# A change to a kernel

A Trainium2 kernel in raw Bass. Each change is traced through the code before it is run; then its result is given, and at the end why.

## The inputs

From the reference program:

~~~python
D_MODEL = 2048
BATCH = 1
SEQ = 256
DEPTH = 2
HEAD_DIM = 128
DN_HEADS = 6
DN_CONV = 4
DN_CHUNK = 64
POOL_WINDOWS = (2, 4, 8, 16)
POOL_GROUPS = 4
POOL_GROUP_DIM = 128
SWA_HEADS = 6
SWA_KV_HEADS = 2
SWA_WINDOW = 128
SWA_BLOCK = 128
ROPE_THETA = 10000.0
D_FF = 5632
FFN_CONV = 3
NORM_EPS = 1e-6
DN_W = DN_HEADS * HEAD_DIM
POOL_W = POOL_GROUPS * POOL_GROUP_DIM
SWA_W = SWA_HEADS * HEAD_DIM
SWA_KV_W = SWA_KV_HEADS * HEAD_DIM
MIX_W = DN_W + POOL_W + SWA_W
IN_SIZES = (3 * DN_W, DN_W, DN_HEADS, DN_HEADS, POOL_W, SWA_W, SWA_KV_W, SWA_KV_W)
IN_W = int(sum(IN_SIZES))
IN_OFFSETS = tuple(int(v) for v in np.cumsum(IN_SIZES)[:-1])
kernel_name = "hybrid_parallel_heads_deltanet_pool_swa"
_drawn_inputs = setup_inputs
def setup_inputs(seed: int = 0) -> dict:
    key = jax.random.key(seed)
    ks = jax.random.split(key, 24)
    f32 = jnp.float32
    def nrm(k, shape, scale):
        return jax.random.normal(k, shape, f32) * scale
    def gain(k, shape):
        return 1.0 + 0.02 * jax.random.normal(k, shape, f32)
    x = jax.random.normal(ks[0], (BATCH, SEQ, D_MODEL), f32)
    offs = jax.random.randint(ks[1], (BATCH, 1), 0, 1024)
    positions = (offs + jnp.arange(SEQ)[None, :]).astype(jnp.int32)
    dt = jnp.exp(jax.random.uniform(ks[2], (DEPTH, DN_HEADS), f32, math.log(1e-3), math.log(1e-1)))
    return {
        "x": x,
        "positions": positions,
        "norm_mix_pre": gain(ks[3], (DEPTH, D_MODEL)),
        "w_in": nrm(ks[4], (DEPTH, D_MODEL, IN_W), D_MODEL ** -0.5),
        "dn_conv_w": nrm(ks[5], (DEPTH, DN_CONV, 3 * DN_W), DN_CONV ** -0.5),
        "dn_a_log": jnp.log(jax.random.uniform(ks[6], (DEPTH, DN_HEADS), f32, 1.0, 16.0)),
        "dn_dt_bias": dt + jnp.log(-jnp.expm1(-dt)),
        "dn_norm_w": gain(ks[7], (DEPTH, HEAD_DIM)),
        "pool_w": nrm(ks[8], (DEPTH, POOL_GROUPS, POOL_GROUP_DIM, POOL_GROUP_DIM), POOL_GROUP_DIM ** -0.5),
        "pool_scale": gain(ks[9], (DEPTH, POOL_W)),
        "swa_sinks": nrm(ks[10], (DEPTH, SWA_HEADS), 1.0),
        "w_out": nrm(ks[11], (DEPTH, MIX_W, D_MODEL), MIX_W ** -0.5),
        "norm_mix_post": gain(ks[12], (DEPTH, D_MODEL)),
        "norm_ffn_pre": gain(ks[13], (DEPTH, D_MODEL)),
        "ffn_w_up": nrm(ks[14], (DEPTH, D_MODEL, 2 * D_FF), D_MODEL ** -0.5),
        "ffn_conv_w": nrm(ks[15], (DEPTH, FFN_CONV, 2 * D_FF), FFN_CONV ** -0.5),
        "ffn_conv_b": nrm(ks[16], (DEPTH, 2 * D_FF), 0.01),
        "ffn_w_down": nrm(ks[17], (DEPTH, D_FF, D_MODEL), D_FF ** -0.5),
        "norm_ffn_post": gain(ks[18], (DEPTH, D_MODEL)),
    }
def setup_inputs(seed=0):
    import zlib
    import numpy as np
    out = dict(_drawn_inputs(seed))
    spreads = {}
    factors = {'dn_norm_w': 3.948, 'pool_scale': 3.342, 'ffn_conv_b': 4.825, 'norm_ffn_post': 3.385}
    for name, (base, spread) in spreads.items():
        noise = np.random.default_rng([zlib.crc32(name.encode()), seed]).standard_normal(out[name].shape)
        drawn = base * np.exp(spread * noise) if base else spread * noise
        out[name] = jnp.asarray(drawn.astype(out[name].dtype))
    for name, factor in factors.items():
        out[name] = (out[name] * factor).astype(out[name].dtype)
    return out
~~~

## The kernel

This version passes the check below. Parts that the changes do not touch are left out, as marked.

~~~python
from contextlib import ExitStack
import concourse.bass as bass
import itertools
import numpy as np
from concourse import mybir
F32 = mybir.dt.float32
F32R = mybir.dt.float32r
I32 = mybir.dt.int32
ALU = mybir.AluOpType
ACT = mybir.ActivationFunctionType
AX = mybir.AxisListType
P = 128
D = 2048
T = 256
# ... lines 15 to 19 left out
DN_TILES = 3 * DN_H
DN_TAPS = 4
CH = 64
# ... lines 23 to 47 left out
HEAD = [(COL_SK, 40), (COL_SV, 42), (COL_SQ, 0), (COL_SQ + 256, 2), (COL_SQ + 512, 4)]
# ... lines 49 to 64 left out
TURNED = tuple([(a, 0), (b, 0)] + [(bank, n) for bank in rest for n in range(2)]
# ... lines 66 to 68 left out
FILL_FULL = dict(turned=8, normed=2, products=2, n_turned=1, residual=(1, 1, 1, 1, 1), step=(1, 1, 1, 1, 2), uw=2,
                 states=(0.5, 0.5, 0.5, 0.5), steps=(0.5, 0.5, 0.5), out=2.5, end=0)
FILL_LAST = dict(turned=7, normed=2, products=2, n_turned=1, residual=(1, 1, 1, 1, 1), step=(1, 1, 1, 1, 1), uw=2,
# ... lines 72 to 74 left out
R_PRE, R_FFN, R_DNC, R_PS = 0, KT, 2 * KT, 2 * KT + DN_TAPS * DN_TILES
R_DNW = R_PS + NPOOL
R_ONE = R_DNW + 1
R_FC = R_ONE
R_FB = R_FC + FFN_TAPS * 2 * FT
R_ALL = R_FB + 2 * FT
FROWS = R_ALL - R_ONE
# ... lines 82 to 91 stand in the diff
    same = (i // CH) == (j // CH)
# ... lines 93 to 99 stand in the diff
    c[:, C_SWA + P:C_SWA + 2 * P] = np.where(j > i, 0, far)
    c[:, C_SWA + 2 * P:C_SWA + 3 * P] = np.where(j <= i, 0, far)
    for g, w in enumerate(WINDOWS):
        c[:, C_COR + 16 * g:C_COR + 16 * (g + 1)] = w / np.minimum(np.arange(16) + 1, w)
    freq = (1.0 / np.float32(10000.0) ** (np.arange(0, HD, 2, dtype=np.float32) / np.float32(HD))).astype(np.float32)
    c[:, C_INVF] = np.concatenate([freq, freq])
    c[:, C_SGN] = np.where(np.arange(P) < HD // 2, 1, -1)
    return c
def trunk(nc, a, out):
    with ExitStack() as ctx:
# ... lines 110 to 112 left out
        def sem(name):
            if name not in used:
                used[name] = ctx.enter_context(nc.semaphore(name))
            return used[name]
# ... lines 117 to 128 left out
        scr = sb("scratch", [P, 18, 512])
        const = sb("const", [P, C_ALL])
# ... lines 131 to 140 left out
        vec = sb("vec", [P, 11, 4])
        soft = sb("soft", [P, 4, REP, 2])
        mhalf = sb("mhalf", [P, 16])
        inv_rms = sb("inv_rms", [P, T])
        scaled = sb("scaled", [P, 2, 2, T])
        gate_half = scaled[:, 0, 0, :]
        ps = ctx.enter_context(nc.psum_tensor("ps", [P, 8, 512], F32))
# ... lines 148 to 154 stand in the diff
        w_post = scr[:, 8:12, :]
        squares = scr[:, 12:16, :]
        y_ab = scr[:, 16:18, :].rearrange("p a (b n) -> p a b n", b=2)
        half = scr[:, 0:2, :].rearrange("p a (b n) -> p a b n", b=2)
        summed = scr[:, 2:4, :].rearrange("p a (b n) -> p a b n", b=2)
        (q_s, k_s, v_s, z_s, attn, _, _, kbeg, kdec, vb, pw, resid, u_m, e1, e2, vs, gb, eg_row) = (
            scr[:, i, :] for i in range(18))
        inv, o_m, low_m = v_s, e1, e1
# ... lines 163 to 171 stand in the diff
            return flat_scr.rearrange("p (h b n) -> p h b n", h=2, n=CH)[:, :, 0:3:2, :]
        def halves(ap):
            return ap.rearrange("p (m c n) -> p m c n", m=4, c=2)
        def state_bank(c):
            return 2 if c else 6
        rope_x, roped = scr[:, 0:2, :].rearrange("p a (b n) -> p (a b) n", n=T), scr[:, 2:4, :].rearrange("p a (b n) -> p (a b) n", n=T)
# ... lines 178 to 184 left out
        def mats(ap):
            return ap.rearrange("p (m n) -> p m n", m=4)
        def over(vec4):
            return vec4.unsqueeze(2).broadcast_to([P, 4, P])
# ... lines 189 to 196 left out
        def at(l):
            return slice(l, l + 1)
# ... lines 199 to 211 left out
        def hold(eng, s, value):
            eng.wait_ge(s, value)
            eng.sem_inc(sem("passed"), 1)
# ... lines 215 to 236 left out
        def gates_act(act, l):
# ... lines 238 to 242 left out
            act.activation(heads_all[:, l, 0, :], heads_all[:, l, 0, :], ACT.Exp)
            act.drain()
            act.activation(gtmp[:, 1], gtmp[:, 1], ACT.Ln, bias=1.0).then_inc(sem("gate_ln"), 1)
        def decays_act(act, l):
            act.wait_ge(sem("gate_sums"), l + 1)
            act.activation(gate[:, 3], gate[:, 1], ACT.Exp)
            act.activation(gate[:, 4], gtmp[:, 3], ACT.Exp)
            act.activation(gate[:, 5:7].rearrange("p v h t -> p (v h t)"), ps[:, 7, 24:48],
                           ACT.Exp).then_inc(sem("gate_exp"), 1)
        def swa_act(act, l, kv, more, last, begin):
            v = l * SWA_KV + kv + 1
            act.wait_ge(sem("v_turned"), v)
            act.activation(v_tok, ps[:, 2, 0:T], ACT.Copy).then_inc(sem("v_tok_ready"), 1)
# ... lines 256 to 258 left out
            for i in range(REP):
                for b in range(2):
                    pr = prob[:, i, 0:P] if b == 0 else prob[:, i, P:3 * P]
                    act.activation(pr, pr, ACT.Exp, bias=soft[:, 1, i, b:b + 1],
                                   accum_out=soft[:, 3, i, b:b + 1])
            act.activation(soft[:, 2], soft[:, 2], ACT.Exp).then_inc(sem("exps_done"), 1)
            more(1, 2, 3)
            act.wait_ge(sem("p_turned"), v)
            for i in range(REP):
                ins = act.activation(prob_t[:, i, :], ps[:, 5 + i, 0:3 * P], ACT.Copy)
# ... lines 269 to 274 left out
        def pool_act(act, l):
            act.wait_ge(sem("pool_mixed"), l + 1)
            for g in range(NPOOL):
                ins = act.activation(act_t[:, T_POOL + g, :], ps[:, 3 + 3 * (g // 2), (g % 2) * T:(g % 2 + 1) * T],
                                     ACT.Copy, scale=par_all[:, l, R_PS + g:R_PS + g + 1])
            ins.then_inc(sem("pool_out"), 1)
        def silu_qkv(act, l, g, ahead=0, parts=(0, 1, 2)):
            bufs = ((0, T_QKV), (1, T_QKV + DN_H), (2, T_QKV + 2 * DN_H))
            hold(act, sem("dn_tapped"), l * 9 + 3 * g + (3 * ahead + parts[-1] + 1))
# ... lines 284 to 287 left out
        def delta_act(act, l, g, more, begin, ahead, last=False):
# ... lines 289 to 291 left out
            act.activation(e2, ps[:, 3, :], ACT.Square).then_inc(sem("k_squared"), 1)
            for c in range(2):
                act.activation(halves(e1)[:, :, 1 - c, :], halves(q_s)[:, :, c, :],
                               ACT.Square).then_inc(sem("q_squared"), 1)
            act.wait_ge(sem("delta_out"), v)
            hold(act, sem("evacuated"), l * A_PAIRS + 4 * g + (P_GROUP + 4 + 2))
            act.activation(z_s, act_t[:, bass.ds(2 * g + T_Z, 2), :].rearrange("p a n -> p (a n)"),
                           ACT.Silu).then_inc(sem("dn_silued"), 1)
            act.preload_act_table_set("exp_and_others")
# ... lines 301 to 316 stand in the diff
            begin(1)
            more(11)
            act.wait_ge(sem("uw_done"), v)
            act.activation(u_m, ps[:, 5, :], ACT.Copy).then_inc(sem("u_copied"), 1)
            if not last:
                act.preload_act_table_set("silu_and_others")
            act.wait_ge(sem("attn_ready"), v)
# ... lines 324 to 328 left out
            for c in range(2):
                r = slice(CH * (1 - c), CH * (2 - c))
                act.activation(e2[r, :], ps[r, state_bank(c), :], ACT.Square).then_inc(sem("o_squared"), 1)
            for c in range(2):
                r = slice(CH * (1 - c), CH * (2 - c))
                act.activation(o_m[r, :], ps[r, state_bank(c), :], ACT.Copy).then_inc(sem("o_copied"), 1)
            more(14, 15)
        def gate_x_dve(dve, l):
            dve.drain()
            dve.tensor_tensor(gtmp[:, 0], ba[:, :, DN_H:NBA].rearrange("p t h -> p h t"),
                              heads_all[:, l, 1, :].unsqueeze(2).broadcast_to([P, DN_H, TT]), ALU.add)
            dve.drain().then_inc(sem("gate_x"), 1)
        def gates_dve(dve, l):
# ... lines 342 to 344 left out
            dve.tensor_scalar(gtmp[:, 2], gtmp[:, 2], 1.0, None, ALU.add)
            dve.drain()
            dve.tensor_tensor(gtmp[:, 0], gtmp[:, 0], gtmp[:, 1], ALU.add)
            dve.reciprocal(gate[:, 2], gtmp[:, 2])
            dve.drain()
            dve.scalar_tensor_tensor(gate[:, 0], gtmp[:, 0], -1.0,
                                     heads_all[:, l, 0, :].unsqueeze(2).broadcast_to([P, DN_H, TT]), ALU.mult, ALU.mult)
            dve.drain().then_inc(sem("gate_g_ready"), 1)
        def decays_dve(dve, l):
# ... lines 354 to 356 left out
            dve.tensor_tensor(gtmp[:, 3].rearrange("p h t -> p (h t)"), ps[:, 7, 12:24],
                              gate[:, 1].rearrange("p h t -> p (h t)"), ALU.subtract)
            dve.drain().then_inc(sem("gate_sums"), 1)
        def rope_dve(dve, l, kv):
# ... lines 361 to 363 left out
            for src, c0, n in ((q3, 0, 3), (k1, 3, 1)):
                for to, of in ((0, 64), (64, 0)):
                    dve.tensor_tensor(rope_x[to:to + 64, c0:c0 + n, :], src[of:of + 64],
                                      sin_t[of:of + 64, :].unsqueeze(1).broadcast_to([64, n, T]), ALU.mult)
                dve.tensor_tensor(roped[:, c0:c0 + n, :], src, cos_t[:].unsqueeze(1).broadcast_to([P, n, T]),
                                  ALU.mult)
            dve.drain()
            dve.tensor_tensor(roped, roped, rope_x, ALU.add).then_inc(sem("roped"), 1)
        def swa_dve(dve, l, kv, more, finish, taps):
# ... lines 373 to 381 left out
            sinks = heads_all[:, l, 2, 3 * kv:3 * kv + 3].unsqueeze(2).broadcast_to([P, REP, 2])
# ... lines 383 to 385 left out
            dve.tensor_tensor(soft[:, 2], sinks, soft[:, 0], ALU.subtract)
# ... lines 387 to 390 left out
            dve.tensor_tensor(soft[:, 3], soft[:, 3], soft[:, 2], ALU.add)
# ... lines 392 to 394 left out
            for b, sl in ((0, slice(0, P)), (1, slice(P, 3 * P))):
                n = P * (b + 1)
                dve.tensor_tensor(prob[:, :, sl], prob[:, :, sl],
                                  soft[:, 3, :, b].unsqueeze(2).broadcast_to([P, REP, n]), ALU.mult)
# ... lines 399 to 411 left out
        def delta_dve(dve, l, g, more, finish, taps, windowed=None, second=3):
# ... lines 413 to 417 left out
            G, GC, BETA, EG, KD = (gate_g[:, i, :] for i in range(5))
            dve.tensor_copy(mats(gb), over(G)).then_inc(sem("g_spread"), 1)
            dve.wait_ge(sem("k_squared"), v)
            dve.tensor_reduce(vec[:, 1, :], mats(e2), AX.X, ALU.add)
            dve.tensor_tensor(vec[:, 6, :], BETA, EG, ALU.mult)
            dve.drain()
            dve.tensor_scalar(vec[:, 1, :], vec[:, 1, :], EPS, None, ALU.add)
            dve.drain().then_inc(sem("k_ms"), 1)
            more(0)
            dve.tensor_tensor(mats(kdec), mats(ps[:, 3, :]), over(KD), ALU.mult)
            dve.wait_ge(sem("k_rs"), v)
            dve.tensor_tensor(vec[:, 2, :], vec[:, 3, :], vec[:, 3, :], ALU.mult)
            dve.tensor_tensor(vec[:, 7, :], BETA, vec[:, 3, :], ALU.mult)
            dve.drain()
            dve.tensor_tensor(vec[:, 6, :], vec[:, 6, :], vec[:, 2, :], ALU.mult)
            dve.scalar_tensor_tensor(vec[:, 10, :], BETA, -1.0, vec[:, 2, :], ALU.mult, ALU.mult)
            dve.drain()
            dve.tensor_tensor(mats(kbeg), mats(ps[:, 3, :]), over(vec[:, 6, :]), ALU.mult)
            dve.wait_ge(sem("kv_turned"), 2 * v)
            dve.tensor_tensor(mats(vb), mats(ps[:, 4, :]), over(vec[:, 7, :]), ALU.mult)
# ... lines 438 to 465 stand in the diff
                more(4 + k)
# ... lines 467 to 480 stand in the diff
            taps(1)
            dve.memset(state, 0.0)
            more(10)
            dve.wait_ge(sem("w_done"), v)
            for c in range(2):
                dve.tensor_copy(w_of[:, :, c, :], halves(ps[:, W_BANKS[c], :])[:, :, c, :])
# ... lines 487 to 489 left out
            for n in range(4):
                t, c = n // 2, n % 2
                for h in range(2):
                    m, b = 2 * h + t, c ^ h
                    r = slice(CH * b, CH * (b + 1))
                    dve.wait_ge(sem("ws_done"), 8 * v - 7 + 2 * n + h)
                    dve.tensor_tensor(v_new[r, h * P:(h + 1) * P], mats(u_m)[r, m, :],
                                      mats(ps[r, state_bank(b), :])[:, m, :],
                                      ALU.subtract).then_inc(sem("v_new_ready"), 1)
# ... lines 499 to 504 left out
                if n < 3:
                    for h in range(2):
                        dve.wait_ge(sem("state_add"), 6 * v - 5 + 2 * n + h)
                        sh = state[:, h * P:(h + 1) * P]
                        dve.scalar_tensor_tensor(sh, sh, gate_g[:, 5 + (c ^ h), 2 * h + t:2 * h + t + 1],
                                                 ps[:, 3 + 4 * h, 0:P], ALU.mult,
                                                 ALU.add).then_inc(sem("state_ready"), 1)
# ... lines 512 to 516 left out
            dve.tensor_reduce(vec[:, 8, :], mats(e2), AX.X, ALU.add)
            dve.drain()
            dve.scalar_tensor_tensor(vec[:, 8, :], vec[:, 8, :], 1.0 / HD, vec[:, 4, :], ALU.mult, ALU.add)
# ... lines 520 to 523 left out
            dve.tensor_tensor(mats(o_m), mats(o_m), over(vec[:, 9, :]), ALU.mult).then_inc(sem("o_ready"), 1)
# ... lines 525 to 535 left out
        def gates_pe(pe, l):
            pe.wait_ge(sem("gate_g_ready"), l + 1)
            gm = gate[:, 0].rearrange("p h t -> p (h t)")
            chunk0, chunk1 = (block[:, CH * c:CH * c + 1].broadcast_to([P, P]) for c in range(2))
            for i, w in enumerate((upper, block, chunk0, chunk1)):
                ins = pe.matmul(ps[:, 7, 12 * i:12 * (i + 1)], w, gm, start=True, stop=True)
            ins.then_inc(sem("gate_summed"), 1)
        def swa_pe(pe, l, kv, more):
# ... lines 544 to 546 left out
            for t in range(TT):
                ins = pe.transpose(ps[:, 2, t * P:(t + 1) * P], act_t[:, T_SV + kv, t * P:(t + 1) * P], ident)
# ... lines 549 to 555 left out
            if kv == 0:
                hold(pe, sem("gate_exp"), l + 1)
            pe.wait_ge(sem("p_ready"), v)
            for i in range(REP):
                for b in range(3):
                    ins = pe.transpose(ps[:, 5 + i, b * P:(b + 1) * P], prob[:, i, b * P:(b + 1) * P], ident)
# ... lines 562 to 565 left out
            for i in range(REP):
                bank, c = 3 + i // 2, (i % 2) * T
                pt = prob_t[:, i, :]
                pe.matmul(ps[:, bank, c:c + P], v_tok[:, 0:P], pt[:, 0:P], start=i != 1, stop=True,
                          skip_group_check=True)
                pe.matmul(ps[:, bank, c + P:c + T], v_tok[:, 0:P], pt[:, P:2 * P], start=False, stop=False,
                          skip_group_check=True)
                ins = pe.matmul(ps[:, bank, c + P:c + T], v_tok[:, P:T], pt[:, 2 * P:3 * P], start=False,
                                stop=True, skip_group_check=True)
# ... lines 575 to 583 left out
        def delta_pe(pe, l, g, more, fill, tail=None, begin=False):
            def four(bank, w, r):
                w, r = mats(w), mats(r)
                for m in range(4):
                    ins = pe.matmul(ps[:, bank, m * P:(m + 1) * P], w[:, m, :], r[:, m, :], start=True, stop=True)
                return ins
            def diagonal(bank, w, r):
# ... lines 591 to 597 stand in the diff
                for m in range(4):
                    for c in range(2):
# ... lines 600 to 610 stand in the diff
                    ins = pe.transpose(ps[:, bank, m * P:(m + 1) * P], mats(src)[:, m, :], ident)
                return ins
            v = l * NG + g + 1
            def turn_kv(v):
                for i, src in enumerate((k_s, v_s)):
                    pe.wait_ge(sem("dn_silued"), 4 * v - 2 + i)
                    turn(3 + i, src).then_inc(sem("kv_turned"), 1)
            if begin:
                turn_kv(v)
# ... lines 620 to 648 stand in the diff
                for c in range(2):
                    r = slice(CH * c, CH * (c + 1))
                    ins = pe.matmul(ps[r, 5, m * P:(m + 1) * P], chunk(inv, c)[:, m, :], vb[r, m * P:(m + 1) * P],
                                    start=m == 0, stop=True, skip_group_check=True)
            ins.then_inc(sem("uw_done"), 1)
            more(fill["uw"])
            for n in range(4):
                t, c = n // 2, n % 2
                def rows_of(h):
                    return slice(CH * (c ^ h), CH * ((c ^ h) + 1))
                for h in range(2):
                    m, b = 2 * h + t, c ^ h
                    pe.wait_ge(sem("state_ready"), 8 * v - 7 + 2 * n + h)
                    pe.matmul(ps[:, state_bank(b), m * P:(m + 1) * P],
                              wq[:, m, 2 * b:2 * b + 2, :].rearrange("p c n -> p (c n)"),
                              state[:, h * P:(h + 1) * P], start=True, stop=False,
                              skip_group_check=True).then_inc(sem("ws_done"), 1)
                more(fill["states"][n])
                hold(pe, sem("v_new_ready"), 8 * v - 7 + 2 * n + 1)
                if n < 3:
                    for h in range(2):
                        m = 2 * h + t
                        pe.matmul(ps[:, 3 + 4 * h, 0:P], kdec[rows_of(h), m * P:(m + 1) * P],
                                  v_new[rows_of(h), h * P:(h + 1) * P],
# ... lines 673 to 680 stand in the diff
                    ins.then_inc(sem("o_done"), 1)
                if n < 3:
                    more(fill["steps"][n])
            more(fill["out"])
            pe.wait_ge(sem("o_copied"), 2 * v)
            if tail is None:
# ... lines 687 to 690 left out
            turn(7, o_m).then_inc(sem("o_turned"), 1)
            more(fill["end"])
        def param_loads(l):
# ... lines 694 to 702 left out
            rest = [(rows2[p0:p0 + r1 - r0, l, b, :], src[l, r0:r1, :])
                    for src, r0, r1, b, p0 in ((fc, 0, 128, 0, 0), (fc, 128, 256, 1, 0),
                                               (fc, 256, 264, 2, 0), (fb, 0, 88, 2, 8))]
            rest += [(heads_all[:, l, i, :], a[name][at(l), :].broadcast_to([P, DN_H]))
# ... lines 707 to 709 left out
        def _(sp):
# ... lines 711 to 714 left out
            def first_pair(s):
                dst, src = raw_a[:, 1, 4 * s:4 * s + 4, :], w_in[0, :, 4 * s:4 * s + 4, HEAD[0][0]:HEAD[0][0] + 256]
                if s < 3:
                    sp.dma_start(dst, src).then_inc(sem(f"first_in{s}"), 16)
                else:
                    sp.dma_start(dst, src).then_inc(landed[1], 16)
# ... lines 721 to 723 left out
            def pair(l, q, j, dst, src):
                sp.wait_ge(lo_done, l * SUBS + 8 * j + (4 * q if q < 3 else 4 * q + 4))
                sp.dma_start(dst, src).then_inc(landed[slot(l, q)], 16)
# ... lines 727 to 732 left out
            def post_weights(l, name):
                sp.dma_start(w_post.rearrange("p a n -> p (a n)"),
                             a[name][at(l), :].broadcast_to([P, D])).then_inc(sem("post_w_in"), 16)
            for l in range(DEPTH):
                sp.wait_ge(sem("mixed"), l + 1)
                if l == 0:
# ... lines 739 to 741 left out
                    sp.dma_start(const[:, C_U:C_ALL], a["consts"][:, C_U:C_ALL]).then_inc(sem("const_in"), 16)
                    sp.dma_start(scr[:, 0, 0:T].bitcast(I32),
                                 a["positions"].broadcast_to([P, T])).then_inc(sem("pos_in"), 16)
# ... lines 745 to 788 left out
        def _(pool):
            pool.memset(mhalf[:], -0.5).then_inc(sem("mhalf_set"), 1)
            pool.wait_ge(sem("mhalf_set"), 1)
            def root(dst, src, n, of, value, done):
                pool.wait_ge(sem(of), value)
                pool.tensor_tensor(dst, src, mhalf[:, 0:n], ALU.pow).then_inc(sem(done), 1)
# ... lines 795 to 798 left out
            def windows(l):
                hold(pool, sem("evacuated"), l * A_PAIRS + (N_IN + 2))
                hold(pool, sem("uw_done"), NG * l + NG)
# ... lines 802 to 806 left out
                for i in range(1, NPOOL):
                    src, dst = win[i % 2], win[(i + 1) % 2]
# ... lines 809 to 828 left out
        def _(act):
# ... lines 830 to 832 left out
            def hi_part(l, q, j, s):
# ... lines 834 to 837 left out
                act.activation(w_hi[:, own(q, s), :], raw_part(l, q, s), ACT.Copy).then_inc(hi_done, 1)
# ... lines 839 to 844 left out
            def gate_hi(l):
                act.wait_ge(sem("gates_in"), 16 * l)
                act.activation(gw_hi, gw_k, ACT.Copy).then_inc(hi_done, 4)
            def pre_norm(l, f, col, blocks=range(8), sums=True):
                later = {1: (0, 0), 2: (0, 1), 3: (0, 2), 4: (0, 3), 5: (1, 0), 6: (1, 1)}
                for b in blocks:
                    for k in (2 * b, 2 * b + 1):
                        if k < 2 or k % 2 == 0:
                            act.wait_ge(sem("h_turned"), turned_count(l, f, k))
                        act.activation(h_hi[:, k, :], turned(f, k), ACT.Copy,
                                       scale=par_all[:, l, col + k:col + k + 1]).then_inc(sem("h_hi_done"), 1)
# ... lines 856 to 860 left out
            def post_norm(l, f, hi_next):
                q_last = P_DOWN + N_DOWN - 1 if f else P_OUT + N_OUT - 1
                def square(t, c):
# ... lines 864 to 869 left out
                    bank = bank_of(f, t, c)
# ... lines 871 to 882 left out
            def x_hi(l, q, j, k, subs=None):
                act.wait_ge(sub_used, l * SUBS + 8 * j + (4 * q if subs is None else subs + 4))
                act.activation(h_hi[:, 2 * (q % 2):2 * (q % 2) + 2, :], act_t[:, bass.ds(k, 2), :],
                               ACT.Copy).then_inc(sem("x_hi_done"), 1)
            def out_x_hi(l, xp):
                act.activation(h_hi[:, 2 * xp:2 * xp + 2, :], act_t[:, OUT_TILES[xp]:OUT_TILES[xp] + 2, :],
                               ACT.Copy).then_inc(sem("x_hi_done"), 1)
# ... lines 890 to 894 left out
            act.dma_start(const[:, 0:C_U], a["consts"][:, 0:C_U]).then_inc(sem("ident_in"), 16)
# ... lines 896 to 898 left out
            for l in range(DEPTH):
                if l == 0:
                    for s in range(4):
# ... lines 902 to 905 left out
                        act.activation(w_hi[:, own(1, s), :], raw[:, 1, s * 1024:(s + 1) * 1024],
                                       ACT.Copy).then_inc(hi_done, 1)
# ... lines 908 to 911 left out
                    act.activation(gw_hi, gw_k, ACT.Copy).then_inc(sem("first_gw_hi"), 1)
# ... lines 913 to 917 left out
                for q in range(2, P_GROUP + 1):
                    hi(l, q)
                    if q == 2:
                        act.wait_ge(sub_used, sub_count(l, 0))
                        act.activation(gate_half[0:N2, :], ps[0:N2, GATE_BANK, T:2 * T],
                                       ACT.Copy).then_inc(sem("gate_half"), 1)
                    if l == 0 and q == 3:
                        act.wait_ge(sem("angle_ready"), 1)
                        act.activation(sin_t[:], scr[:, 1, 0:T], ACT.Sin).then_inc(sem("sined"), 1)
                        act.activation(cos_t[:], scr[:, 1, 0:T], ACT.Sin, scale=0.5).then_inc(sem("sined"), 1)
# ... lines 928 to 936 left out
                def conv_begin(q, tile, count):
                    act.wait_ge(sem("conv_scaled"), l * 9 + count)
                    for i in range(2):
                        ins = act.activation(act_t[:, bass.ds(tile + (T_QKV + i), 1), :].rearrange("p a n -> p (a n)"),
                                             scaled[:, q % 2, i, :], ACT.Copy,
                                             scale=par_all[:, l, bass.ds(tile + (R_DNC + 3 * DN_TILES + i), 1)])
# ... lines 943 to 980 left out
                def ffn_half(l, j, ab):
                    act.wait_ge(sub_used, sub_count(l, P_UP + ab, j))
                    act.activation(half[:, ab], up_pair(ab, T), ACT.Copy).then_inc(sem("half_out"), 1)
# ... lines 984 to 1011 left out
        def _(dve):
# ... lines 1013 to 1015 left out
            def lo_part(l, q, j, s):
                dve.wait_ge(hi_done, l * SUBS + 8 * j + (4 * q + s + 1))
                dve.tensor_tensor(w_lo[:, own(q, s), :], raw_part(l, q, s),
                                  w_hi[:, own(q, s), :].bitcast(F32), ALU.subtract).then_inc(lo_done, 1)
            def mean(kind, l, f, t, ssq, ms):
# ... lines 1021 to 1023 left out
                dve.tensor_scalar(small[:, ms + t:ms + t + 1], small[:, ssq + 16 + t:ssq + 17 + t], 1.0 / D, EPS,
                                  ALU.mult, ALU.add).then_inc(sem(kind + "_ms"), 1)
# ... lines 1026 to 1028 left out
            def gate_lo(l):
                dve.wait_ge(hi_done, l * SUBS + 4)
                dve.tensor_tensor(gw_lo, gw_k, gw_hi.bitcast(F32), ALU.subtract).then_inc(lo_done, 4)
            def h_low(l, f, col, b):
                for k in (2 * b, 2 * b + 1):
                    dve.wait_ge(sem("h_hi_done"), 32 * l + (16 * f + (k if b == 0 else 2 * b + 1) + 1))
                    dve.scalar_tensor_tensor(h_lo[:, k, :], turned(f, k), par_all[:, l, col + k:col + k + 1],
                                             h_hi[:, k, :].bitcast(F32), ALU.mult,
                                             ALU.subtract).then_inc(sem("h_lo_done"), 1)
# ... lines 1038 to 1048 left out
            def update_first(l, f):
                dve.wait_ge(sem("post_rs"), 4 * l + (2 * f + 2))
                for i, name in enumerate(("x_first", "x_new1")):
                    xc = x[:, 1, 256 * i:256 * (i + 1)]
                    dve.scalar_tensor_tensor(xc, h_tok[:, 1, 256 * i:256 * (i + 1)], small[:, 45:46], xc,
                                             ALU.mult, ALU.add).then_inc(sem(name), 1)
            def update(l, f, t, c):
# ... lines 1056 to 1058 left out
                dve.scalar_tensor_tensor(xc, h_tok[:, t, c * 512:(c + 1) * 512], small[:, 44 + t:45 + t], xc,
                                         ALU.mult, ALU.add).then_inc(sem(f"x_new{t}"), 1)
            def norm_in(l, f, lo_next, late=lambda t, c: None):
# ... lines 1062 to 1072 left out
                if l == 0 and f == 0:
                    dve.wait_ge(sem("first_gw_hi"), 1)
                    dve.tensor_tensor(gw_lo, gw_k, gw_hi.bitcast(F32), ALU.subtract).then_inc(sem("first_gw_lo"), 1)
                pre_mean(l, f, 0)
                pre_mean(l, f, 1)
            def norm_out(l, f, lo_next):
# ... lines 1079 to 1094 left out
                dve.scalar_tensor_tensor(small[:, 41:42], small[:, 7:8], 1.0 / D, small[:, 21:22], ALU.mult,
                                         ALU.add).then_inc(sem("post_ms"), 1)
# ... lines 1097 to 1118 left out
            def x_lo(l, q, j, k, f, m):
                dve.wait_ge(sem("x_hi_done"), l * (N_OUT + N_DOWN) + f * N_OUT + 2 * j + (m + 1))
                sl = slice(2 * (q % 2), 2 * (q % 2) + 2)
                dve.tensor_tensor(h_lo[:, sl, :], act_t[:, bass.ds(k, 2), :], h_hi[:, sl, :].bitcast(F32),
                                  ALU.subtract).then_inc(sem("x_lo_done"), 1)
            def out_x_lo(l, xp):
                dve.wait_ge(sem("x_hi_done"), l * (N_OUT + N_DOWN) + xp + 1)
                sl = slice(2 * xp, 2 * xp + 2)
                dve.tensor_tensor(h_lo[:, sl, :], act_t[:, OUT_TILES[xp]:OUT_TILES[xp] + 2, :], h_hi[:, sl, :].bitcast(F32),
                                  ALU.subtract).then_inc(sem("x_lo_done"), 1)
# ... lines 1129 to 1169 left out
            for l in range(DEPTH):
# ... lines 1171 to 1173 left out
                def rows(q):
# ... lines 1175 to 1219 left out
                def conv_scale(q, j):
                    dve.wait_ge(sub_used, sub_count(l, q, j))
                    dve.tensor_tensor(scaled[:, q % 2], rows(q), inv_pair, ALU.mult).then_inc(sem("evacuated"), 1)
# ... lines 1223 to 1247 left out
                hold(dve, sem("gate_exp"), l + 1)
# ... lines 1249 to 1276 left out
                for u in range(9, 4 * N_OUT):
                    q, p, _, _ = out_sub(u)
                    lo_part(l, q, 0, p)
                    if u == 9:
                        hold(dve, sem("pool_out"), l + 1)
# ... lines 1282 to 1287 left out
                def taps(l, j, ab):
                    dve.wait_ge(sem("half_out"), l * N_UP + 2 * j + (ab + 1))
                    dve.tensor_tensor(summed[:, ab], up_pair(ab, 0), half[:, ab],
                                      ALU.add).then_inc(sem("evacuated"), 1)
# ... lines 1292 to 1333 left out
        def _(pe):
# ... lines 1335 to 1347 left out
            def up_high(q, s, kk, i):
                k, c = 4 * s + kk, 256 * kk + 128 * i
                pe.matmul(ps[:, up_bank(q - P_UP, i), :], w_hi[:, own(q, s), c:c + P],
                          h_both[:, k, :, :].rearrange("p a n -> p (a n)"), start=k == 0, stop=False,
                          skip_group_check=True)
# ... lines 1353 to 1381 left out
            def h_ready(l, f, k):
                hold(pe, sem("h_lo_done"), 32 * l + (16 * f + k + 1))
            def turn(l, f, c):
                for t in range(TT):
                    turn_half(l, f, c, t)
# ... lines 1387 to 1402 left out
            def turn_two(l, f):
# ... lines 1404 to 1406 left out
                else:
                    pe.wait_ge(sem("first_par"), 16 * N_FIRST)
                    pe.transpose(ps[:, 4, 0:R_ONE], rows1[0:R_ONE, 0, :],
                                 ident[0:R_ONE, 0:R_ONE]).then_inc(sem("params_turned"), 1)
# ... lines 1411 to 1440 left out
            def spread_rms(l, f):
                pe.wait_ge(sem("pre_rs"), 4 * l + (2 * f + 2))
                for t in range(TT):
                    ins = pe.matmul(ps[:, RMS_BANK, t * P:(t + 1) * P], small[:, 52 + t:53 + t].broadcast_to([P, P]),
                                    ident, start=True, stop=True)
# ... lines 1446 to 1463 left out
            def pair_b(l, q, j, m, f, first):
                pe.wait_ge(sem("x_lo_done"), l * (N_OUT + N_DOWN) + f * N_OUT + 2 * j + (m + 1))
                for s in range(4):
                    if first and f == 1 and s == 2:
                        hold(pe, sem("evacuated"), l * A_PAIRS + (N_IN + N_UP + 2))
# ... lines 1469 to 1477 left out
            def out_tile(l, u, t, k, c, at_c):
                _, s, kind, xp = out_sub(u)
                tok, cols = slice(t * P, (t + 1) * P), slice(512 * at_c, 512 * (at_c + 1))
# ... lines 1481 to 1492 left out
            def out_rest(l):
                hold(pe, sem("pool_out"), l + 1)
                for u in range(N_SOON, 4 * N_OUT - 4):
# ... lines 1496 to 1503 left out
                    for t in range(TT):
                        for c in range(2):
                            if u == N_SOON and t == 1 and c == 1:
                                hold(pe, sem("delta_out"), l * NG + NG + 1)
# ... lines 1508 to 1548 left out
            pe.wait_ge(sem("mhalf_set"), 1)
# ... lines 1550 to 1623 left out
~~~

## The check

Each version is built for the chip and then run in the instruction-level simulator with its race detector on. The run must end, and the outputs must be finite and agree with the reference within bounds. A version can fail by a data race, a semaphore race, a deadlock, NaN or inf, wrong values, a read of memory that it has not written, or a refusal by the build. The simulator fills memory that was never written with NaN and refuses most reads of bytes that still belong to an earlier tile.

## Change 1, to the kernel above

~~~diff
--- before.py
+++ after.py
@@ -82,10 +82,12 @@
 C_ID, C_TWO = 0, P
 C_U, C_LS, C_BD = P + NBA, 2 * P + NBA, 3 * P + NBA
 C_SWA = 4 * P + NBA
+C_UP = C_LS + CH
 C_COR = C_SWA + 3 * P
 C_INVF = C_COR + NPOOL * 16
 C_SGN = C_INVF + 1
-C_ALL = C_SGN + 1
+C_IDP = C_SGN + 1
+C_ALL = C_IDP + CH
 def constants():
     c = np.zeros((P, C_ALL), np.float32)
     i, j = np.arange(P)[:, None], np.arange(P)[None, :]
@@ -93,7 +95,10 @@
     c[:, C_ID:C_ID + P] = i == j
     c[:, C_TWO:C_U] = (i % NBA == np.arange(NBA)) & (i < N2)
     c[:, C_U:C_U + P] = same & (i <= j)
-    c[:, C_LS:C_LS + P] = same & (i > j)
+    r, n = i % CH, j[:, 0:CH]
+    c[:, C_LS:C_LS + CH] = r > n
+    c[:, C_UP:C_UP + CH] = r <= n
+    c[:, C_IDP:C_IDP + CH] = r == n
     c[:, C_BD:C_BD + P] = same
     far = np.float32(-1e30)
     c[:, C_SWA:C_SWA + P] = np.where(j <= i, 0, far)
@@ -148,7 +153,7 @@
         ident = const[:, C_ID:C_ID + P]
         two_rows = const[:, C_TWO:C_U]
         upper = const[:, C_U:C_U + P]
-        lower = const[:, C_LS:C_LS + P]
+        lower_p, upper_p, ident_p = (const[:, c0:c0 + CH] for c0 in (C_LS, C_UP, C_IDP))
         block = const[:, C_BD:C_BD + P]
         inv_pair = inv_rms[:].unsqueeze(1).broadcast_to([P, 2, T])
         h_tok = scr[:, 0:8, :].rearrange("p a (b n) -> p (a b n)", b=1).rearrange("p (t d) -> p t d", t=TT)
@@ -163,9 +168,13 @@
         v_new, state = vs[:, 0:256], vs[:, 256:512]
         wq = scr[:, 5:7, :].rearrange("p a (m n) -> p (a m) n", m=2).rearrange("p m (c n) -> p m c n", c=4)
         w_of, qd_of = wq[:, :, 0:4:3, :], wq[:, :, 1:3, :]
-        RESID_BANKS, STEP_BANKS, W_BANKS = (3, 2), (6, 5), (7, 6)
+        RESID_BANK, STEP_BANK, W_BANKS = 3, 6, (7, 2)
+        def packed(ap):
+            return ap[:, 0:4 * CH].rearrange("p (m n) -> p m n", m=4)
         def chunk(ap, c):
-            return mats(ap)[CH * c:CH * (c + 1), :, CH * c:CH * (c + 1)]
+            return packed(ap)[CH * c:CH * (c + 1)]
+        def four_times(mask):
+            return mask.unsqueeze(1).broadcast_to([P, 4, CH])
         def places(i, c):
             n = (5 - 2 * c) * CH
             flat_scr = scr[:, :, :].rearrange("p a n -> p (a n)")[:, i * 512 + CH * c:i * 512 + CH * c + 2 * n]
@@ -301,16 +310,14 @@
             more(0, 1)
             more(2)
             act.wait_ge(sem("decay_arg"), v)
-            act.activation(e1, e1, ACT.Exp, scale=-1.0)
-            act.activation(e2, e2, ACT.Exp).then_inc(sem("decayed"), 1)
+            act.activation(packed(e1), packed(e1), ACT.Exp, scale=-1.0)
+            act.activation(packed(e2), packed(e2), ACT.Exp).then_inc(sem("decayed"), 1)
             act.activation(eg_row, ps[:, 2, :], ACT.Exp).then_inc(sem("eg_spread"), 1)
             more(3, 4)
             more(5)
             for k in range(5):
                 act.wait_ge(sem("residual"), 5 * v - 4 + k)
-                for c in range(2):
-                    act.activation(chunk(resid, c), chunk(ps[:, RESID_BANKS[c], :], c),
-                                   ACT.Copy).then_inc(sem("resid_copied"), 1)
+                act.activation(packed(resid), packed(ps[:, RESID_BANK, :]), ACT.Copy).then_inc(sem("resid_copied"), 1)
                 if k == 0:
                     begin(0)
                 more(6 + k)
@@ -438,28 +445,31 @@
             dve.drain().then_inc(sem("scaled"), 1)
             more(1)
             dve.wait_ge(sem("gc_rows"), v)
-            dve.tensor_tensor(mats(gb), mats(ps[:, 2, :]), over(GC), ALU.subtract)
-            dve.drain()
-            dve.tensor_scalar(e1, gb, 0.0, None, ALU.max)
-            dve.tensor_scalar(e2, gb, 0.0, None, ALU.min)
+            for c in range(2):
+                rows = slice(CH * c, CH * (c + 1))
+                dve.tensor_tensor(chunk(gb, c), halves(ps[:, 2, :])[rows, :, c, :],
+                                  GC[rows].unsqueeze(2).broadcast_to([CH, 4, CH]), ALU.subtract)
+            dve.drain()
+            dve.tensor_scalar(packed(e1), packed(gb), 0.0, None, ALU.max)
+            dve.tensor_scalar(packed(e2), packed(gb), 0.0, None, ALU.min)
             dve.drain().then_inc(sem("decay_arg"), 1)
             dve.tensor_scalar(vec[:, 4, :], ps[:, 5, 0:4], -2.0 * EPS * HD, EPS * EPS * HD, ALU.mult, ALU.add)
             more(2)
             dve.wait_ge(sem("decayed"), v)
             for m in range(4):
-                em = mats(e1)[:, m, :]
-                dve.scalar_tensor_tensor(em, em, vec[:, 10, m:m + 1], lower, ALU.mult, ALU.mult)
+                em = packed(e1)[:, m, :]
+                dve.scalar_tensor_tensor(em, em, vec[:, 10, m:m + 1], lower_p, ALU.mult, ALU.mult)
             dve.drain()
             dve.wait_ge(sem("kk_done"), v)
-            dve.tensor_tensor(pw, ps[:, 6, :], e1, ALU.mult).then_inc(sem("n_ready"), 1)
-            dve.drain()
-            dve.tensor_tensor(mats(low_m), ident.unsqueeze(1).broadcast_to([P, 4, P]), mats(pw), ALU.subtract)
+            dve.tensor_tensor(packed(pw), packed(ps[:, 6, :]), packed(e1), ALU.mult).then_inc(sem("n_ready"), 1)
+            dve.drain()
+            dve.tensor_tensor(packed(low_m), four_times(ident_p), packed(pw), ALU.subtract)
             dve.wait_ge(sem("n_turned"), v)
-            dve.tensor_tensor(mats(inv), mats(ps[:, 5, :]), ident.unsqueeze(1).broadcast_to([P, 4, P]),
-                              ALU.add).then_inc(sem("inv_ready"), 2)
+            dve.tensor_tensor(packed(inv), packed(ps[:, 5, :]), four_times(ident_p),
+                              ALU.add).then_inc(sem("inv_ready"), 1)
             more(3)
             finish(0)
-            dve.tensor_tensor(mats(e2), mats(e2), upper.unsqueeze(1).broadcast_to([P, 4, P]), ALU.mult)
+            dve.tensor_tensor(packed(e2), packed(e2), four_times(upper_p), ALU.mult)
             dve.wait_ge(sem("eg_spread"), v)
             dve.tensor_tensor(qd_of, halves(q_s), halves(eg_row), ALU.mult)
             for k in range(5):
@@ -467,14 +477,13 @@
                 if 1 <= k < DN_TAPS:
                     taps(0, (k,))
                 dve.wait_ge(sem("inv_product"), 5 * v - 4 + k)
-                for c in range(2):
-                    dve.scalar_tensor_tensor(chunk(inv, c), chunk(inv, c), 2.0, chunk(ps[:, STEP_BANKS[c], :], c),
-                                             ALU.mult, ALU.subtract).then_inc(sem("inv_ready"), 1)
+                dve.scalar_tensor_tensor(packed(inv), packed(inv), 2.0, packed(ps[:, STEP_BANK, :]), ALU.mult,
+                                         ALU.subtract).then_inc(sem("inv_ready"), 1)
                 dve.drain()
                 if k == 0:
                     dve.drain()
                     dve.wait_ge(sem("qk_done"), v)
-                    dve.tensor_tensor(attn, ps[:, 7, :], e2, ALU.mult).then_inc(sem("attn_ready"), 1)
+                    dve.tensor_tensor(packed(attn), packed(ps[:, 7, :]), packed(e2), ALU.mult).then_inc(sem("attn_ready"), 1)
                 if k == second:
                     finish(1)
             more(9)
@@ -591,7 +600,7 @@
                 for m in range(4):
                     for c in range(2):
                         cols = slice(m * P + CH * c, m * P + CH * (c + 1))
-                        ins = pe.matmul(ps[CH * c:CH * (c + 1), bank, cols], w[:, cols], r[:, cols], start=m == 0,
+                        ins = pe.matmul(chunk(ps[:, bank, :], c)[:, m, :], w[:, cols], r[:, cols], start=m == 0,
                                         stop=True, skip_group_check=True)
                 return ins
             def by_chunk(banks, w, r):
@@ -600,11 +609,17 @@
                         ins = pe.matmul(halves(ps[:, banks[c], :])[:, m, c, :], mats(w)[CH * c:CH * (c + 1), m, :],
                                         chunk(r, c)[:, m, :], start=m == 0, stop=True, skip_group_check=True)
                 return ins
-            def chunks(banks, w, r):
+            def chunks(bank, w, r):
                 for m in range(4):
                     for c in range(2):
-                        ins = pe.matmul(chunk(ps[:, banks[c], :], c)[:, m, :], chunk(w, c)[:, m, :], chunk(r, c)[:, m, :],
+                        ins = pe.matmul(chunk(ps[:, bank, :], c)[:, m, :], chunk(w, c)[:, m, :], chunk(r, c)[:, m, :],
                                         start=m == 0, stop=True, skip_group_check=True)
+                return ins
+            def turn_chunks(bank, src):
+                for m in range(4):
+                    for c in range(2):
+                        ins = pe.matmul(chunk(ps[:, bank, :], c)[:, m, :], chunk(src, c)[:, m, :],
+                                        ident_p[CH * c:CH * (c + 1)], start=m == 0, stop=True, skip_group_check=True)
                 return ins
             def turn(bank, src):
                 for m in range(4):
@@ -620,29 +635,31 @@
                 return
             more(fill["turned"])
             pe.wait_ge(sem("q_squared"), 2 * v)
-            for m in range(4):
-                pe.matmul(ps[:, 5, m:m + 1], mats(e1)[:, m, :], mhalf[:, 0:1], start=True, stop=True)
             pe.wait_ge(sem("g_spread"), v)
             for m in range(4):
-                ins = pe.matmul(ps[:, 2, m * P:(m + 1) * P], mats(gb)[:, m, :], upper, start=True, stop=True)
+                pe.matmul(ps[:, 2, m * P:(m + 1) * P], mats(gb)[:, m, :], upper, start=True, stop=True)
+            for m in range(4):
+                for c in range(2):
+                    ins = pe.matmul(ps[CH * c:CH * (c + 1), 5, m:m + 1], halves(e1)[:, m, c, :], mhalf[:, 0:1],
+                                    start=m == 0, stop=True, skip_group_check=True)
             ins.then_inc(sem("gc_rows"), 1)
             diagonal(6, k_s, k_s).then_inc(sem("kk_done"), 1)
             pe.wait_ge(sem("delta_out"), v)
             diagonal(7, k_s, q_s).then_inc(sem("qk_done"), 1)
             more(fill["normed"])
             more(fill["products"])
-            pe.wait_ge(sem("n_ready"), v)
             pe.wait_ge(sem("eg_spread"), v)
-            turn(5, pw).then_inc(sem("n_turned"), 1)
+            hold(pe, sem("n_ready"), v)
+            turn_chunks(5, pw).then_inc(sem("n_turned"), 1)
             more(fill["n_turned"])
             for k in range(5):
-                hold(pe, sem("inv_ready"), 12 * v - 10 + 2 * k)
-                chunks(RESID_BANKS, inv, low_m).then_inc(sem("residual"), 1)
+                hold(pe, sem("inv_ready"), 6 * v - 5 + k)
+                chunks(RESID_BANK, inv, low_m).then_inc(sem("residual"), 1)
                 more(fill["residual"][k])
-                hold(pe, sem("resid_copied"), 10 * v - 8 + 2 * k)
-                chunks(STEP_BANKS, resid, inv).then_inc(sem("inv_product"), 1)
+                hold(pe, sem("resid_copied"), 5 * v - 4 + k)
+                chunks(STEP_BANK, resid, inv).then_inc(sem("inv_product"), 1)
                 more(fill["step"][k])
-            pe.wait_ge(sem("inv_ready"), 12 * v)
+            pe.wait_ge(sem("inv_ready"), 6 * v)
             pe.wait_ge(sem("attn_ready"), v)
             by_chunk(W_BANKS, kbeg, inv).then_inc(sem("w_done"), 1)
             for m in range(4):
@@ -673,8 +690,7 @@
                                   start=True, stop=True).then_inc(sem("state_add"), 1)
                 for h in range(2):
                     m, b = 2 * h + t, c ^ h
-                    cols = slice(m * P + CH * b, m * P + CH * (b + 1))
-                    ins = pe.matmul(ps[rows_of(1 - h), state_bank(b), m * P:(m + 1) * P], attn[rows_of(h), cols],
+                    ins = pe.matmul(ps[rows_of(1 - h), state_bank(b), m * P:(m + 1) * P], packed(attn)[rows_of(h), m, :],
                                     v_new[rows_of(h), h * P:(h + 1) * P], start=False, stop=True,
                                     skip_group_check=True)
                 if n == 3:
~~~

### Trace

1. Hunks in order.
 - Constants: `C_UP`, `C_IDP`, `C_ALL` grows by `CH`; `C_LS` becomes two 64-column masks.
 - Views: `lower_p`, `upper_p`, `ident_p`; `lower` goes.
 - Helpers: `RESID_BANK` 3, `STEP_BANK` 6, `W_BANKS` (7, 2); `packed`, `chunk`, `four_times`.
 - ACT: packed exponentials; one `resid` copy per step, so `resid_copied` rises 5 per group.
 - DVE: packed `gb`, `e1`, `e2`, `pw`, `low_m`, `inv`, `attn`; `inv_ready` rises 6 per group.
 - PE: `diagonal`, `chunks`, `turn_chunks`; q sums in bank 5 split by chunk and moved after bank 2; new counts; packed `attn` read in the output step.

2. Constants. The 128 columns at `C_LS` now hold r > n (first 64) and r <= n (next 64), so `C_UP + CH` equals `C_BD`: no overlap. `C_IDP` is `C_SGN + 1` and its 64 columns end at `C_ALL`. `r` is [128,1], `n` is [1,64], so each assignment is [128,64]. With r the row within its chunk, the masks are the old block-diagonal masks folded. The load `const[:, C_U:C_ALL]` carries all three, in the DMA that also brings `upper`. The waits on `const_in` are in left-out lines. PE uses `upper` in the `gc_rows` product before `ident_p`, so the same arrival covers it. Growth is 256 bytes a partition; the total cannot be formed.

3. Packed geometry. `packed(ap)` is columns 0:256 as [P,4,64]; `chunk(ap, c)` takes rows 64c to 64c+63. In `diagonal(6, ...)`, m=0 c=0 writes rows 0-63 columns 0-63; m=0 c=1 rows 64-127 columns 0-63; m=3 c=1 rows 64-127 columns 192-255. All 128 rows by 256 columns are written, so the packed reads meet no unwritten word.

4. Does `start=m == 0` lose a chunk? On the Trainium skill's PSUM page, a first matmul clears flags for the bank over the 32-partition quadrants it writes. Chunk 0 clears quadrants 0-1, chunk 1 clears 2-3. At m=1..3 the flags of columns 64m onwards are clear, so the matmul overwrites. For chunk 1 at m=0, chunk 0's quadrants are untouched. The values stand.

5. Do two row tiles collide in one bank? `chunks` puts operands of rows 0-63 and 64-127 into one bank, where the old code used two. The PSUM page quotes a vendor rule against different row tiles in one bank at once; the collision it reports as measured was for one bank and one quadrant. Here chunk 0 lands in quadrants 0-1 and chunk 1 in 2-3. The untouched `uw` loop already interleaves exactly this shape in bank 5: `ps[r, 5, ...]` from `chunk(inv, c)`. That shows the check admits the form, though the quoted rule leaves a doubt about silicon. `by_chunk` writes all partitions from different row tiles, and it keeps separate banks 7 and 2.

6. Moved q sums. ACT writes the squares into `halves(e1)[:, :, 1 - c, :]`. Old: row i of bank 5 column m came from `e1` column i of m. New: rows 64c on come from half c: the same rows, the same values. `gc_rows` now sits on the last of these, after the bank 2 matmuls; the tensor engine page says matmuls complete in program order. So DVE's later overwrite of `e1` and `gb`, and its read of `ps[:, 5, 0:4]`, follow. PE still waits for `q_squared` at 2v first.

7. Decay arguments. For c=1, `halves(ps[:, 2, :])[64:128, :, 1, :]` is [64,4,64], and `GC[rows]` broadcasts to [64,4,64]. Each is the old diagonal block. One PSUM input, one SBUF input, same start partition: legal. A `dve.drain()` stands before `packed(gb)` is read. ACT waits `decay_arg` and works in place on the same columns; DVE waits `decayed` before the masks. ACT's `eg_row` still reads all of bank 2, which is not overwritten yet.

8. First inverse. `packed(pw)` is bank 6 times `e1`; `low_m`, which is `e1`, is written after a drain from `pw`. PE passes `hold(pe, sem("n_ready"), v)`, then `turn_chunks(5, pw)` gives each block's transpose: lhsT [64,64], rhs the [64,64] identity at the same partitions. Does it overwrite q sums in bank 5 too early? The read into `vec[:, 4, :]` is issued before `n_ready`'s instruction with a later drain between, so it is over. `inv` takes `v_s`; DVE waited `kv_turned` at 2v earlier, so PE has finished with `v_s`.

9. Counts at v=1. `inv_ready`: 1 after the first inverse, then 2 to 6. PE holds 6-5+k: 1,2,3,4,5, then waits 6. At v=2 the base is 6; k=0 holds 7, k=4 holds 11, the end waits 12. `resid_copied`: 5v-4+k gives 1..5, then 6..10, one per copy. `residual` and `inv_product` keep 5v-4+k. No circular wait: `residual`, copy, product, `inv_ready`, next. Other waits on the two rescaled counters in left-out lines cannot be seen.

10. Bank reuse in the loop. Bank 3: DVE's `kbeg` and `kdec` reads and ACT's square precede `inv_ready`. At k=1 PE rewrites bank 3 after `inv_ready` 2, which needs the product that followed the copy of bank 3. Bank 6: `kk` is read before `n_ready`; at k=1 PE rewrites it after `resid_copied` 2, later than DVE's step-0 read. Bank 7 is read by DVE for `attn` at k=0 while PE uses 3 and 6: different banks.

11. W in bank 2. Before `by_chunk((7, 2), ...)` PE waits `inv_ready` 6v and `attn_ready`, and has waited `eg_spread`, so DVE's and ACT's reads of 7 and 2 are over. Afterwards `state_bank(1)` is 2, so could n=0, h=1 overwrite W before `w_of` is copied? The copy statements carry no increment; PE waits `state_ready` at 8v-7 and 8v-6, raised in left-out lines after both copies. The old W bank 6 was `state_bank(0)`, written even earlier at h=0, so an earlier increment is no new hazard. DVE's order is memset, copies, then those lines.

12. `attn` consumer. Old columns m*128 + 64b of rows 64b, with b = c^h, are now `packed(attn)[rows_of(h), m, :]`: n=0 h=1 gives b=1, rows 64-127, m=2. Same block, [64,64]. Bank 5 for `uw` was last read before `inv_ready` 6v-5. Nothing printed reads columns 256-511 of the packed buffers before a full rewrite.

13. Weighing. No certain fault was found in the printed lines. The riskiest new access is W's use of bank 2, closed by `pe.wait_ge(sem("eg_spread"), v)` before and `state_ready` after. What remains is a hidden waiter on a rescaled counter, the two-row-tile writes, or space. The forecast is that the version passes.

Verdict before the run: it passes the check (chance of passing: 85 in 100).

### Result

The version passed the check. It also gave the right result on a Trainium2 chip.

## Why change 1 passed

A near version failed with a data race:

~~~text
RaceCondition: Single-core race (core 0)
WRITE(scratch) without proper synchronization with prior op READ(scratch) which is PE instruction #1113, but this WRITE is only synchronized with PE instructions through #1112.
Prior Instruction I-6508 :  PE Matmult out=[dt.float32@ps_set+2560:[[4096, 64], [1, 1]]] in=[dt.float32@mhalf_set:[[16, 128], [1, 1]], dt.float32@scratch_set+6656:[[9216, 128], [1, 64]]] start_tensor_calc=True stop_tensor_calc=True tile_size=(128, 64) tile_position=(0, 0) 
[cut]
~~~

From that version to this one:

~~~diff
--- before.py
+++ after.py
@@ -638,10 +638,10 @@
             pe.wait_ge(sem("g_spread"), v)
             for m in range(4):
-                ins = pe.matmul(ps[:, 2, m * P:(m + 1) * P], mats(gb)[:, m, :], upper, start=True, stop=True)
-            ins.then_inc(sem("gc_rows"), 1)
+                pe.matmul(ps[:, 2, m * P:(m + 1) * P], mats(gb)[:, m, :], upper, start=True, stop=True)
             for m in range(4):
                 for c in range(2):
-                    pe.matmul(ps[CH * c:CH * (c + 1), 5, m:m + 1], halves(e1)[:, m, c, :], mhalf[:, 0:1],
-                              start=m == 0, stop=True, skip_group_check=True)
+                    ins = pe.matmul(ps[CH * c:CH * (c + 1), 5, m:m + 1], halves(e1)[:, m, c, :], mhalf[:, 0:1],
+                                    start=m == 0, stop=True, skip_group_check=True)
+            ins.then_inc(sem("gc_rows"), 1)
             diagonal(6, k_s, k_s).then_inc(sem("kk_done"), 1)
             pe.wait_ge(sem("delta_out"), v)
@@ -649,6 +649,6 @@
             more(fill["normed"])
             more(fill["products"])
-            pe.wait_ge(sem("n_ready"), v)
             pe.wait_ge(sem("eg_spread"), v)
+            hold(pe, sem("n_ready"), v)
             turn_chunks(5, pw).then_inc(sem("n_turned"), 1)
             more(fill["n_turned"])
~~~

The order most easily lost is between the moved q sums and DVE's reuse of `e1`. Before the change those matmuls stood ahead of the bank 2 products, whose last one raised `gc_rows`. Now they follow bank 2, so the increment must follow them too. `ins.then_inc(sem("gc_rows"), 1)` sits after the loop and on its last matmul. DVE waits `gc_rows` at `v` before it writes `packed(gb)`, then `packed(e1)`. The skill's tensor engine page says matmuls complete in program order, so that one increment covers all twelve.

The near version raised `gc_rows` on the last bank 2 matmul. Its message names PE instruction #1113, which writes `ps_set+2560` (5 × 512: bank 5, column 0) over 64 rows, and reads `scratch_set+6656` (13 × 512: `e1`) over 64 columns. That is the q sum for m=0, c=0. The write is ordered only through #1112, likely the last bank 2 matmul. The write itself is not named; likely it is `dve.tensor_scalar(packed(e1), packed(gb), 0.0, None, ALU.max)`. The deciding rule, that a semaphore orders only what it covers, comes from the code and the message. The hunk that changes the `n_ready` wait does not bear on this pair.

The trace in hindsight. Step 6 decided it: it put `gc_rows` on the last q sum and tied that to DVE's overwrite of `e1`. Step 13 ranked bank 2 as riskiest, while the near version broke at step 6's place.

Step 5 is false in "exactly this shape": the `uw` matmuls write 128 columns each, `chunks` writes 64. The row halves and the shared bank do match.

Step 11 rested on left-out lines for where `state_ready` is raised. Steps 2 and 9 left the `const_in` waits and other users of the rescaled counters open. The pass settles these for the checker. The chip's right result answers step 5's silicon doubt for the runs made.

To carry over. When matmuls that read a buffer are moved behind the one that carries the release semaphore, check that the increment moved to the last of them, before the other engine overwrites that buffer.
